# A change to a kernel

A Trainium2 kernel in raw Bass. Each change is traced through the code before it is run; then its result is given, and at the end why.

## The inputs

From the reference program:

~~~python
D_MODEL = 2048
BATCH = 1
SEQ = 256
DEPTH = 2
DIFF_HEADS = 6
DIFF_HD = 64
DIFF_VD = 2 * DIFF_HD
GLA_HEADS = 4
GLA_DK = 64
GLA_DV = 128
GLA_GATE_RANK = 16
GLA_TAU = 16.0
GLA_CHUNK = 64
MLA_HEADS = 6
MLA_Q_RANK = 512
MLA_KV_RANK = 256
MLA_NOPE = 128
MLA_ROPE = 64
MLA_VD = 128
ROPE_THETA = 10000.0
D_FF = 5632
Q_BLOCK = 128
EPS = 1e-6
IN_SPLIT_SIZES = (
    DIFF_HEADS * 2 * DIFF_HD,
    DIFF_HEADS * 2 * DIFF_HD,
    DIFF_HEADS * DIFF_VD,
    GLA_HEADS * GLA_DK,
    GLA_HEADS * GLA_DK,
    GLA_HEADS * GLA_DV,
    GLA_GATE_RANK,
    GLA_HEADS * GLA_DV,
    MLA_Q_RANK,
    MLA_KV_RANK,
    MLA_ROPE,
)
IN_COLS = sum(IN_SPLIT_SIZES)
MIX_WIDTH = DIFF_HEADS * DIFF_VD + GLA_HEADS * GLA_DV + MLA_HEADS * MLA_VD
kernel_name = "hybrid_diffattn_gla_mla_parallel_heads"
_drawn_inputs = setup_inputs
def setup_inputs(seed: int = 0) -> dict:
    key = jax.random.key(seed)
    ks = jax.random.split(key, 24)
    f32 = jnp.float32
    def w(k, shape, fan_in):
        return jax.random.normal(k, shape, f32) * (fan_in ** -0.5)
    def gain(k, shape):
        return 1.0 + 0.02 * jax.random.normal(k, shape, f32)
    return {
        "x": jax.random.normal(ks[0], (BATCH, SEQ, D_MODEL), f32),
        "positions": jnp.broadcast_to(jnp.arange(SEQ, dtype=jnp.int32), (BATCH, SEQ)),
        "attn_norm": gain(ks[1], (DEPTH, D_MODEL)),
        "w_in": w(ks[2], (DEPTH, D_MODEL, IN_COLS), D_MODEL),
        "diff_lambda_q1": 0.1 * jax.random.normal(ks[3], (DEPTH, DIFF_HD), f32),
        "diff_lambda_k1": 0.1 * jax.random.normal(ks[4], (DEPTH, DIFF_HD), f32),
        "diff_lambda_q2": 0.1 * jax.random.normal(ks[5], (DEPTH, DIFF_HD), f32),
        "diff_lambda_k2": 0.1 * jax.random.normal(ks[6], (DEPTH, DIFF_HD), f32),
        "diff_subln": gain(ks[7], (DEPTH, DIFF_VD)),
        "gla_gate_w": w(ks[8], (DEPTH, GLA_GATE_RANK, GLA_HEADS * GLA_DK), GLA_GATE_RANK),
        "gla_gate_b": 0.01 * jax.random.normal(ks[9], (DEPTH, GLA_HEADS * GLA_DK), f32),
        "gla_norm": gain(ks[10], (DEPTH, GLA_DV)),
        "mla_q_norm": gain(ks[11], (DEPTH, MLA_Q_RANK)),
        "mla_w_q_b": w(ks[12], (DEPTH, MLA_Q_RANK, MLA_HEADS * (MLA_NOPE + MLA_ROPE)), MLA_Q_RANK),
        "mla_kv_norm": gain(ks[13], (DEPTH, MLA_KV_RANK)),
        "mla_w_kv_b": w(ks[14], (DEPTH, MLA_KV_RANK, MLA_HEADS * (MLA_NOPE + MLA_VD)), MLA_KV_RANK),
        "w_out": w(ks[15], (DEPTH, MIX_WIDTH, D_MODEL), MIX_WIDTH),
        "ffn_norm": gain(ks[16], (DEPTH, D_MODEL)),
        "w_gate": w(ks[17], (DEPTH, D_MODEL, D_FF), D_MODEL),
        "w_up": w(ks[18], (DEPTH, D_MODEL, D_FF), D_MODEL),
        "w_down": w(ks[19], (DEPTH, D_FF, D_MODEL), D_FF),
        "final_norm": gain(ks[20], (D_MODEL,)),
    }
def setup_inputs(seed=0):
    import zlib
    import numpy as np
    out = dict(_drawn_inputs(seed))
    spreads = {}
    factors = {'diff_subln': 4.107,
     'gla_gate_b': 8.0,
     'gla_norm': 6.468,
     'mla_q_norm': 8.0,
     'mla_kv_norm': 8.0,
     'ffn_norm': 2.921,
     'final_norm': 2.873}
    for name, (base, spread) in spreads.items():
        noise = np.random.default_rng([zlib.crc32(name.encode()), seed]).standard_normal(out[name].shape)
        drawn = base * np.exp(spread * noise) if base else spread * noise
        out[name] = __import__('jax').numpy.asarray(drawn.astype(out[name].dtype))
    for name, factor in factors.items():
        out[name] = (out[name] * factor).astype(out[name].dtype)
    return out
~~~

## The kernel

This version passes the check below. Parts that the changes do not touch are left out, as marked.

~~~python
from contextlib import ExitStack
import numpy as np
import concourse.bass as bass
from concourse import mybir
F32 = mybir.dt.float32
F32R = mybir.dt.float32r
U8 = mybir.dt.uint8
I32 = mybir.dt.int32
ALU = mybir.AluOpType
ACT = mybir.ActivationFunctionType
AX = mybir.AxisListType
P = 128
D_MODEL, SEQ, DEPTH = 2048, 256, 2
# ... lines 14 to 16 left out
ROPE_THETA, D_FF, EPS = 10000.0, 5632, 1e-6
NT = SEQ // P
KT = D_MODEL // P
FT = D_FF // P
NCH = 512
FF_CHUNKS = D_FF // NCH
LEAD = 3
# ... lines 24 to 36 left out
LATE = [(part + g * G3, G3) for g in range(2) for part in (0, DIFF_QK)] + [(2 * DIFF_QK + g * G3, G3) for g in range(2)]
# ... lines 38 to 43 left out
U_FF = U_OUT + 4 * (D_MODEL // NCH)
BODY = 8 + D_MODEL // NCH
U_SECOND = U_FF + 8
U_BODY = U_SECOND + BODY
FIRST_SET = 1
LOOP_FROM = 2
U_PEEL = U_BODY + BODY * (FF_CHUNKS - 1 - LOOP_FROM)
# ... lines 51 to 57 stand in the diff
R_OUT = R_LATE + len(LATE) // 2
R_FF = R_OUT + 2
OUT_KT = [[6, 7, 8, 9], [10, 11, 12, 13], [14, 15, 0, 1], [2, 3, 4, 5]]
LEVELS = [64, 32, 16, 8, 4, 2, 1, 0]
N_LEVELS = 1 + len(LEVELS)
# ... lines 63 to 71 left out
def last_unit(c):
    if c < len(EARLY):
        return max(n for n, (chunk, _) in enumerate(EARLY_UNITS) if chunk == c)
# ... lines 75 to 138 left out
def bank_rounds():
    used = {b: 0 for b in (4, 5, 6, 7)}
    of = {}
    def take(layer, key, banks):
        of[layer, key] = {}
        for b in banks:
            of[layer, key][b] = used[b]
            used[b] += 1
    for layer in range(DEPTH):
# ... lines 148 to 184 left out
SET_CHUNKS = FF_CHUNKS - FIRST_SET
SETS = (0, 3, 4, 6)
PAIRS = (1, 2, 5, 7)
K_SET = len(SETS)
SECOND_SETS, SECOND_PAIRS = (3, 4, 6), (0, 1, 2, 5, 7)
SECOND_TILES = (8, 9), (10, 11), (12, 13), (3, 7), (14, 15)
N_SETS = len(SECOND_SETS) + K_SET * (FF_CHUNKS - LOOP_FROM)
DOWN_BANKS = (4, 6), (5, 7), (0, 1), (2, 3)
TURN_BANKS = 4, 6
# ... lines 194 to 198 left out
def program(nc, x, positions, w_in, w_q_b, w_kv_b, w_out, w_gate, w_up, w_down, gate_w, gains, rows,
            final_norm, consts, levels, causal, out):
    with ExitStack() as ctx:
        def sem(name):
            return ctx.enter_context(nc.semaphore(name))
# ... lines 204 to 212 left out
        def arena(name, shape, dt, word):
            return place(name, shape, dt, arena_at + 4 * word)
# ... lines 215 to 238 left out
        cross = arena("cross", [P, 2, 2, P], F32, A_CROSS)
        gate_z = arena("gate_z", [P, 2, SEQ], F32, A_ATT)
        gate_e = arena("gate_e", [P, 2, SEQ], F32, A_ATT + 2 * SEQ)
        lam_prod = arena("lam_prod", [P, 2 * DIFF_HD], F32, A_CROSS)
        ones = arena("ones", [P, SEQ], F32, A_CROSS)
# ... lines 244 to 251 stand in the diff
        kept = [arena(f"kept{i}", [P, NCH], F32, 32 * SEQ + NCH * i) for i in range(5)]
        sums = [arena(f"sums{i}", [P, 3, NCH], F32, 42 * SEQ + 3 * NCH * i) for i in range(3)]
        sums_lo = [arena(f"sums_lo{i}", [P, 3, NCH], F32R, 42 * SEQ + 3 * NCH * i) for i in range(3)]
        sums_hi = [arena(f"sums_hi{i}", [P, 3, NCH], F32R, 60 * SEQ + 3 * NCH * i) for i in range(3)]
        x_whole = arena("x_whole", [P, 2 * K_SET, SEQ], F32, 60 * SEQ)
# ... lines 257 to 273 left out
        resid = sb("resid", [P, NT, D_MODEL], F32)
# ... lines 275 to 295 left out
        bank = [ctx.enter_context(nc.psum_tensor(f"bank{i}", [P, NCH], F32)) for i in range(8)]
        full = [sem(f"full{s}") for s in range(4)]
        first_in = [sem(f"first_in{k}") for k in range(len(PIECES))]
        warm_made = sem("warm_made")
        first_hi, first_lo = sem("first_hi"), sem("first_lo")
        full_x, hi_made_x, lo_made_x = sem("full_x"), sem("hi_made_x"), sem("lo_made_x")
        hi_made = [sem(f"hi_made{s}") for s in range(4)]
        lo_made = [sem(f"lo_made{s}") for s in range(4)]
        used = [sem(f"used{s}") for s in range(4)]
        acc_out_act = [sem(f"acc_out_act{p}") for p in range(2)]
        acc_out_vec = [sem(f"acc_out_vec{p}") for p in range(2)]
        bank_full = {b: sem(f"bank_full{b}") for b in (4, 5, 6, 7)}
        bank_free = {b: sem(f"bank_free{b}") for b in (4, 5, 6, 7)}
        setup_in, rows_in, halves_made = sem("setup_in"), sem("rows_in"), sem("halves_made")
        consts_in, masks_in, masks_made = sem("consts_in"), sem("masks_in"), sem("masks_made")
        x_in = [sem(f"x_in{c}") for c in range(4)]
# ... lines 312 to 317 stand in the diff
        m_squared, qa_scaled = sem("m_squared"), sem("qa_scaled")
        qa_hi_made = sem("qa_hi_made")
        roped, krt_cleared = sem("roped"), sem("krt_cleared")
        gate_neg, gate_ln, gate_silu = sem("gate_neg"), sem("gate_ln"), sem("gate_silu")
        span_made, decay_made, level_made = sem("span_made"), sem("decay_made"), sem("level_made")
        gla_mixed, diff_mixed = sem("gla_mixed"), sem("diff_mixed")
        masked, exped, probs_made = sem("masked"), sem("exped"), sem("probs_made")
        sums_inverted = sem("sums_inverted")
        lam_dot, lam_exp = sem("lam_dot"), sem("lam_exp")
        silu_made, act_made = sem("silu_made"), sem("act_made")
        turned, ft_hi_made, ft_lo_made = sem("turned"), sem("ft_hi_made"), sem("ft_lo_made")
        xs_raw, xs_hi_made, xs_made = sem("xs_raw"), sem("xs_hi_made"), sem("xs_made")
        sum_chain, sums_made, raw_hi_made = sem("sum_chain"), sem("sums_made"), sem("raw_hi_made")
        first_kept, combined, combine_chain = sem("first_kept"), sem("combined"), sem("combine_chain")
        gate_made, up_made = sem("gate_made"), sem("up_made")
        positions_made, angles, waves = sem("positions_made"), sem("angles"), sem("waves")
        act_chain, vec_chain = sem("act_chain"), sem("vec_chain")
        stored = sem("stored")
# ... lines 336 to 353 left out
        def in_set(n):
            return U_SECOND <= n < U_LAST and (n - U_SECOND) % BODY in sets_of(n)
        def sums_of(n):
            return sets_of(n).index((n - U_SECOND) % BODY) % 3
        def set_index(n):
            q = sets_of(n).index((n - U_SECOND) % BODY)
# ... lines 360 to 372 left out
        def _(sp):
            def load_x(c):
                part = slice(c * NCH, (c + 1) * NCH)
                sp.dma_start(resid[:, :, part], x[:, part].rearrange("(t p) d -> p t d", p=P)).then_inc(x_in[c], 16)
# ... lines 377 to 384 left out
            def load(quad, n, sources, second_first=False):
# ... lines 386 to 388 left out
                sp.wait_ge(used[s], quad + 1)
# ... lines 390 to 395 left out
            def halves_of(w, layer, kts, col, cols):
                kts = list(kts)
                cut = (len(kts) + 1) // 2
                return [w[layer, part[0] * P:(part[-1] + 1) * P, bass.ds(col, cols)] for part in (kts[:cut], kts[cut:])]
            for layer in range(DEPTH):
                def quad(n):
                    return layer * QUADS + n // 4
# ... lines 403 to 425 left out
                for pair in range(2):
                    for i in range(8):
                        n = U_OUT + 8 * pair + i
                        load(quad(n), n, [part for kts in (OUT_KT[i // 2][:2], OUT_KT[i // 2][2:])
                                          for part in [w_out[layer, kts[0] * P:(kts[1] + 1) * P,
                                                             bass.ds((2 * pair + i % 2) * NCH, NCH)]]])
                def load_gate_up(n0, turn, f):
# ... lines 433 to 441 left out
                def load_sets(n0, turn, f):
                    for i in range(8):
                        n = n0 + i
                        s = n % 4
                        sp.wait_ge(used[s], quad(n) + turn + 1)
# ... lines 447 to 473 left out
            sp.wait_ge(act_made, DEPTH * FF_CHUNKS * NT)
# ... lines 475 to 483 left out
        def _(pe):
# ... lines 485 to 488 left out
            for layer in range(DEPTH):
                def need(s, per_layer, k):
                    pe.wait_ge(s, layer * per_layer + k)
# ... lines 492 to 502 left out
                def unit(n, kts, parity, operand, first, last, turn=0, norm=None, midway=()):
# ... lines 504 to 506 left out
                    if not opening:
                        pe.wait_ge(lo_made[s], made(layer * QUADS + n // 4, n) + turn)
# ... lines 509 to 540 left out
                    mm.then_inc(used[s], 1)
# ... lines 542 to 553 left out
                def norm_turn(which, rounds, at=None):
                    at = layer if at is None else at
                    for r in rounds:
                        if at == 0 and which == "norm1":
                            pe.wait_ge(x_in[r // 2], 16)
                        else:
                            pe.wait_ge(x_added, at * X_ADDS + NT * (r // 2 + 1) + (ADDS if which == "norm2" else 0))
# ... lines 561 to 577 left out
                def mla_unit(h, kv):
# ... lines 579 to 583 left out
                    pe.wait_ge(lo_made[s], made(layer * QUADS + n // 4, n))
# ... lines 585 to 604 left out
                    mm.then_inc(used[s], 1)
# ... lines 606 to 669 left out
                def diff_turn(i):
                    g, part = i // 2, i % 2
                    projected_by_now(7 + i)
                    for b, heads in ((6, (0, 1)), (7, (2,))):
                        ps = bank_taken(("diff_turn", i), b)
                        for k, h in enumerate(heads):
                            for t in range(NT):
                                col = part * DIFF_QK + (3 * g + h) * P
# ... lines 678 to 784 left out
                def ff_turn(f, banks):
                    pe.wait_ge(act_made, layer * (FF_CHUNKS * NT) + NT * f + NT)
                    for half, b in enumerate(banks):
                        for i in range(2):
                            for t in range(NT):
                                j = 2 * half + i
                                mm = transpose(bank[b][:, i * SEQ + t * P:i * SEQ + (t + 1) * P],
                                               act_sb[:, t, j * P:(j + 1) * P])
                        mm.then_inc(turned, 1)
# ... lines 794 to 800 stand in the diff
                            acc_taken(half, R_FF)
                        else:
                            pe.wait_ge((silu_made, act_made)[half], layer * (FF_CHUNKS * NT) + NT * f)
                        for u in range(4):
                            unit(n0 + 4 * half + u, range(4 * u, 4 * u + 4), half, normed, u == 0, u == 3,
                                 norm="norm2" if n0 == U_FF and half == 0 else None)
                            if n0 == U_FF and half == 0 and u == 0:
                                norm_turn("norm2", range(KT // 4, KT // 2))
                            if half == 0 and u == 1 and n0 != U_FF:
                                ff_turn(f - 1, TURN_BANKS)
# ... lines 811 to 818 left out
                def set_unit(n, q, f, turn, first, last, own=False):
                    s = n % 4
                    pe.wait_ge(lo_made[s], made(layer * QUADS + n // 4, n) + turn)
# ... lines 822 to 826 left out
                    if first:
                        pe.wait_ge(act_made, layer * (FF_CHUNKS * NT) + NT * f)
                        added(f - 2, 4)
                    product(7, mixed_x[0], summed[1], first or own, last)
                    product(5, mixed_x[2], summed[0], first or own, last)
                    if first:
                        added(f - 2, 6)
                    product(0, token(0, q), raw[0], first, False)
                    product(1, mixed_x[3], raw[2], first, False)
                    if first:
                        added(f - 2, 8)
# ... lines 838 to 841 left out
                    product(6, mixed_x[1], raw[3], first or own, last).then_inc(used[s], 1)
                def pair_unit(n, kts, turn, start, stop, by_token=False):
                    s = n % 4
                    pe.wait_ge(lo_made[s], made(layer * QUADS + n // 4, n) + turn)
                    order = [(i, t) for t in range(NT) for i in range(2)] if by_token else \
                            [(i, t) for i in range(2) for t in range(NT)]
                    for i, t in order:
                        if by_token and (i, t) == (0, 1):
                            pe.wait_ge(act_made, layer * (FF_CHUNKS * NT) + NT)
                        for part in range(2):
                            mm = product(2 * t + part, token(t, kts[i]),
                                         (blocks(w_hi[s])[:, 2 * part + i, :], blocks(w_lo[s])[:, 2 * part + i, :]),
                                         i == 0 and start[2 * t + part], stop and i == 1)
                    mm.then_inc(used[s], 1)
                def gate_up_sets(f, n0, turn=0):
                    for i in range(8):
                        if i in SETS:
                            set_unit(n0 + i, SETS.index(i), f, turn, SETS.index(i) == 0, SETS.index(i) == K_SET - 1)
                        else:
                            m = PAIRS.index(i)
                            pair_unit(n0 + i, (2 * K_SET + 2 * m, 2 * K_SET + 2 * m + 1), turn,
                                      [False] * 3 + [m == 0], m == len(PAIRS) - 1)
                def gate_up_second():
                    n0 = U_SECOND
                    for i in range(8):
                        if i == 0:
                            pe.wait_ge(silu_made, layer * (FF_CHUNKS * NT) + NT)
# ... lines 869 to 874 left out
                        if i == 1:
                            ff_turn(0, TURN_BANKS)
                def down(f, c, n0, turn=0, after_set=True):
# ... lines 878 to 885 left out
                    elif c == 2:
                        if after_set:
                            pe.wait_ge(up_made, layer * SET_CHUNKS + f + 2 - FIRST_SET)
                        else:
                            pe.wait_ge(act_made, layer * (FF_CHUNKS * NT) + NT * (f + 2))
                    n = n0 + c
                    s = n % 4
                    pe.wait_ge(lo_made[s], made(layer * QUADS + n // 4, n) + turn)
                    for k in range(4):
                        for t in range(NT):
                            mm = product(DOWN_BANKS[c][t], tuple(x[0][:, k, t * P:(t + 1) * P] for x in (f_hi, f_lo)),
                                         (blocks(w_hi[s])[:, k, :], blocks(w_lo[s])[:, k, :]), k == 0, k == 3)
                    mm.then_inc(used[s], 1)
                def last_down(f):
                    hidden_in(f)
                    last = layer == DEPTH - 1
                    for t, c in LAST_ORDER[last]:
# ... lines 903 to 908 left out
                        else:
                            pe.wait_ge(lo_made[s], made(layer * QUADS + n // 4, n))
                        b, adds = LAST_BANK[last][t, c]
                        added(f - 1, adds)
                        for k in range(4):
                            mm = product(b, tuple(x[1][:, k, t * P:(t + 1) * P] for x in (f_hi, f_lo)),
# ... lines 915 to 921 stand in the diff
                for c in range(4):
                    down(0, c, U_SECOND + 8)
                added(0, 2)
                ff_turn(1, TURN_BANKS)
                with pe.Fori(LOOP_FROM, FF_CHUNKS - 1) as f:
# ... lines 927 to 929 left out
                    added(f - 1, 2)
                    ff_turn(f, TURN_BANKS)
                gate_up_sets(FF_CHUNKS - 1, U_PEEL)
                for c in range(4):
                    down(FF_CHUNKS - 2, c, U_PEEL + 8)
                    if c == 2:
                        added(FF_CHUNKS - 2, 2)
                        ff_turn(FF_CHUNKS - 1, TURN_BANKS)
                last_down(FF_CHUNKS - 1)
        @block.scalar
        def _(act):
# ... lines 941 to 948 left out
            act.activation(warm[:, :], halves[:, 0:1], ACT.Copy)
            def round_unit(quad, n):
# ... lines 951 to 953 left out
                act.activation(w_hi[s][:, 0:kts * cols], stage[s][:, 0:kts * cols], ACT.Copy).then_inc(hi_made[s], 1)
            def round_first(i):
                n, k, m = PIECES[i]
                part = slice(k * NCH, (k + m) * NCH)
                act.wait_ge(first_in[i], 16)
                act.activation(w_hi[n][:, part], stage[n][:, part], ACT.Copy).then_inc(first_hi, 1)
            for layer in range(DEPTH):
                count[0] = 0
                def need(s, per_layer, k):
                    act.wait_ge(s, layer * per_layer + k)
# ... lines 964 to 966 left out
                def complete(n):
                    need(used[n % 4], QUADS, n // 4 + 2)
                def gain(i):
                    return gain_sb[:, layer, i:i + 1]
                def square(t, c, added, nth):
                    need(x_added, X_ADDS, added)
                    need(squared, 2 * ADDS, nth)
                    act.activation(junk[:, :], resid[:, t, c * NCH:(c + 1) * NCH], ACT.Square,
# ... lines 975 to 978 left out
                def norm_hi(which, rounds, at):
                    g0 = G_ATTN if which == "norm1" else G_FFN
                    for r in rounds:
                        b = norm_bank(at, which, r)
                        act.wait_ge(bank_full[b], ROUND[at, (which, r)][b] + 1)
                        for i in range(2):
                            kt = 2 * r + i
                            act.activation(xt_hi[:, kt, :], bank[b][:, i * SEQ:(i + 1) * SEQ], ACT.Copy,
                                           scale=gain_sb[:, at, g0 + kt:g0 + kt + 1]).then_inc(xt_hi_made, 1)
                def opening():
# ... lines 989 to 995 left out
                    for c in range(4):
# ... lines 997 to 1003 left out
                        for t in range(NT):
# ... lines 1005 to 1007 left out
                            act.activation(junk[:, :], resid[:, t, c * NCH:(c + 1) * NCH], ACT.Square,
# ... lines 1009 to 1013 left out
                def norm2():
                    for r in range(KT // 2):
                        if r in (KT // 4, KT // 4 + 2):
                            n = U_FF + (r - KT // 4) // 2 + 1
                            round_unit(layer * QUADS + n // 4, n)
                        norm_hi("norm2", [r], layer)
                    squares_of(3, ADDS)
                def evac(c):
# ... lines 1022 to 1025 left out
                    act.activation(projected(0, col, cols), bank[2 * (c % 2)][:, 0:cols], ACT.Copy, scale=rstd_x[:, 0:1])\
# ... lines 1027 to 1052 left out
                def gla_turn(_):
                    ps = bank_in(("gla_turn", 0), 6)
                    act.activation(grt[:, :], ps[0:GLA_RANK, 0:SEQ], ACT.Copy).then_inc(bank_free[6], 1)
# ... lines 1056 to 1073 left out
                def rope_turn(_):
                    ps = bank_in(("rope_turn", 0), 4)
                    act.activation(qrt[:, 0:2, :].rearrange("p a b -> p (a b)"), ps[:, :], ACT.Copy)\
# ... lines 1077 to 1079 left out
                    act.activation(krt[0:64, 0, :], ps[0:64, SEQ:2 * SEQ], ACT.Copy)
                    act.activation(krt[64:128, 1, :], ps[64:128, SEQ:2 * SEQ], ACT.Copy)
                    act.activation(qrt[:, 2, :], ps[:, 0:SEQ], ACT.Copy).then_inc(bank_free[5], 1)
                def diff_turn(i):
                    dst = dkt if i % 2 else dqt
                    ps = bank_in(("diff_turn", i), 6)
                    act.activation(dst[:, 0:2, :].rearrange("p a b -> p (a b)"), ps[:, :], ACT.Copy)\
                       .then_inc(bank_free[6], 1)
                def head_exp(j):
# ... lines 1089 to 1093 left out
                    for branch in range(1 if j < MLA_HEADS else 2):
                        for t in range(NT):
                            k = 4 * (j % 2) + 2 * branch + t
                            part = e_of(j)[branch][:, t * P:t * P + (t + 1) * P]
                            last = act.activation(part, part, ACT.Exp, bias=nmx[:, k:k + 1], scale=scale,
                                                  accum_out=esum[:, k:k + 1])
                    last.then_inc(exped, 1)
                def head_turn(j):
                    ps = bank_in(("head_turn", j), 4)
                    act.activation(pt[PT_OF[j]][:, :], ps[:, 0:3 * P], ACT.Copy).then_inc(bank_free[4], 1)
                def mix_turn(kt0):
                    ps = bank_in(("mix_turn", kt0), mix_bank(kt0))
                    hi, _, at = mixed(kt0)
                    act.activation(hi[:, at:at + 2, :].rearrange("p a b -> p (a b)"), ps[:, :], ACT.Copy)\
# ... lines 1108 to 1115 left out
                for n in range(U_FF):
# ... lines 1117 to 1123 left out
                    if (1 if layer == 0 else 0) <= n < U_FF - LEAD + 1:
                        round_unit(layer * QUADS + (n + LEAD) // 4, n + LEAD)
                    if n >= U_OUT and (n - U_OUT) % 8 >= 6 and n < U_FF - 1:
                        squares_of(2 * ((n - U_OUT) // 8) + (n - U_OUT) % 2, ADDS)
                norm2()
                def ff_turn(f, banks, to):
                    for half, b in enumerate(banks):
                        act.wait_ge(turned, layer * (2 * FF_CHUNKS) + 2 * f + half + 1)
                        dst = f_hi[to][:, 2 * half:2 * half + 2, :].rearrange("p a b -> p (a b)")
                        act.activation(dst, bank[b][:, :], ACT.Copy).then_inc(ft_hi_made, 1)
                def prepare(n, turn=0, sets=0, between=None):
                    quad = layer * QUADS + n // 4 + turn
                    if not in_set(n):
                        round_unit(quad, n)
                        if between:
                            between()
                        return
                    s = n % 4
                    act.wait_ge(full[s], made(quad, n) * 32)
                    act.activation(w_hi[s][:, 0:3 * NCH], stage[s][:, 0:3 * NCH], ACT.Copy).then_inc(raw_hi_made, 1)
                    if between:
                        between()
                    act.wait_ge(sums_made, layer * N_SETS + set_index(n) + 1 + sets)
                    act.activation(w_hi[s][:, 3 * NCH:], stage[s][:, 3 * NCH:], ACT.Copy)
                    act.activation(sums_hi[sums_of(n)][:, :, :], sums[sums_of(n)][:, :, :], ACT.Copy).then_inc(hi_made[s], 1)
                def gate_up(f, n0):
                    for i in range(8):
                        prepare(n0 + i + LEAD)
                        if i == 1 and n0 != U_FF:
                            ff_turn(f - 1, TURN_BANKS, 0)
                        if i == 3:
                            if n0 == U_FF:
                                need(rstd_made, len(POW), POW["norm2"] + 1)
                            act.wait_ge(used[3], layer * QUADS + (n0 + 3) // 4 + 2)
# ... lines 1158 to 1160 left out
                        if i == 5 and n0 == U_FF:
                            act.wait_ge(xs_raw, layer + 1)
                            act.activation(xs_hi[:, :, :, :], xs[:, :, :, :], ACT.Copy).then_inc(xs_hi_made, 1)
                def gate_up_sets(f, n0, turn=0, sets=0):
                    for i in range(8):
                        if i == SETS[-1] + 1:
                            act.wait_ge(used[SETS[-1] % 4], layer * QUADS + (n0 + SETS[-1]) // 4 + 2 + turn)
                            act.activation(kept[0][:, :], bank[4][:, :], ACT.Copy).then_inc(first_kept, 1)
                        prepare(n0 + i + LEAD, turn, sets)
                        if n0 == U_SECOND and i == 1:
                            ff_turn(0, TURN_BANKS, 0)
                def silus(f):
                    for t in range(NT):
# ... lines 1174 to 1185 stand in the diff
                with act.Fori(LOOP_FROM, FF_CHUNKS - 1) as f:
                    gate_up_sets(f, U_BODY, 3 * f - 3 * LOOP_FROM, K_SET * f - K_SET * LOOP_FROM)
                    down(f - 1, U_BODY + 8, 3 * f - 3 * LOOP_FROM, K_SET * f - K_SET * LOOP_FROM)
                gate_up_sets(FF_CHUNKS - 1, U_PEEL)
# ... lines 1190 to 1201 stand in the diff
                        round_unit(layer * QUADS + n // 4, n)
                        if c >= 2:
                            norm_hi("norm1", range(2 * c - 4, 2 * c - 2), layer + 1)
                        if c < 3:
                            for t in range(NT):
                                square(t, c, X_ADDS + NT * c + t + 1, 2 * ADDS + NT * c + t)
                    continue
                for t in range(NT):
                    for c in range(4):
                        square(t, c, X_ADDS + 4 * t + c + 1, 2 * ADDS + 4 * t + c)
                    act.wait_ge(rstd_made, DEPTH * len(POW) + t + 1)
                    for i in range(2):
                        act.wait_ge(gain_taken, 2 * t + i + 1)
                        cols = slice((2 + i) * NCH, (3 + i) * NCH)
                        act.activation(xn[:, t, cols], xn[:, t, cols], ACT.Copy, scale=rstd_x[:, t:t + 1])\
# ... lines 1217 to 1219 left out
        def _(pool):
# ... lines 1221 to 1224 left out
            for layer in range(DEPTH):
                def need(s, per_layer, k):
                    pool.wait_ge(s, layer * per_layer + k)
# ... lines 1228 to 1231 left out
                for n in range(U_FF):
                    for name, arg in HOOKS.get(n, []):
# ... lines 1234 to 1236 left out
                            power("gla", 8)
                        if name == "rope_turn":
                            need(span_made, N_LEVELS - 1, N_LEVELS - 1)
                            pool.memset(krt[64:128, 0, :], 0.0)
                            pool.memset(krt[0:64, 1, :], 0.0).then_inc(krt_cleared, 1)
# ... lines 1242 to 1247 stand in the diff
        @block.vector
        def _(vec):
            count = [0]
            def rest_of_unit(quad, n):
                s = n % 4
# ... lines 1253 to 1257 left out
            for i, free in enumerate([*used, *bank_free.values()]):
                vec.memset(mx[:, i:i + 1], 0.0).then_inc(free, 1)
            def rest_of_first(i):
                n, k, m = PIECES[i]
                part = slice(k * NCH, (k + m) * NCH)
                vec.wait_ge(first_hi, i + 1)
                vec.tensor_tensor(w_lo[n][:, part], stage[n][:, part], w_hi[n][:, part].bitcast(F32), ALU.subtract)\
                   .then_inc(first_lo, 1)
            for layer in range(DEPTH):
                count[0] = 0
                def need(s, per_layer, k):
                    vec.wait_ge(s, layer * per_layer + k)
# ... lines 1270 to 1280 left out
                def complete(n):
                    need(used[n % 4], QUADS, n // 4 + 2)
# ... lines 1283 to 1286 left out
                def scaled(n, width, of):
                    vec.tensor_scalar(ms[:, 0:n], of, 1.0 / width, EPS, ALU.mult, ALU.add).then_inc(ms_made, 1)
# ... lines 1289 to 1300 left out
                def mean_square(seen):
                    need(squared, 2 * ADDS, ADDS * seen + ADDS)
                    link(vec.tensor_reduce(ms[:, 0:NT], ssq[:, :, :], AX.X, ALU.add))
                    scaled(NT, D_MODEL, ms[:, 0:NT])
                def opening():
# ... lines 1306 to 1311 left out
                    for c in range(4):
# ... lines 1313 to 1320 left out
                        vec.memset(esum[:, c:c + 1], 1.0).then_inc(x_added, NT)
# ... lines 1322 to 1325 left out
                def norm2():
                    for r in range(KT // 2):
                        if r in (KT // 4, KT // 4 + 2):
                            n = U_FF + (r - KT // 4) // 2 + 1
                            rest_of_unit(layer * QUADS + n // 4, n)
# ... lines 1331 to 1340 left out
                def angles_made(_):
                    inv = k_sb[:, K_INV:K_INV + 32]
                    for t in range(NT):
                        ang, turns = sin_sb[:, t, 0, :], cos_sb[:, t, 0, :]
                        link(vec.tensor_scalar(ang, inv, pos_f[:, t:t + 1], None, ALU.mult))
                        link(vec.tensor_scalar(turns, ang, 1.0 / (2 * np.pi), ROUNDER, ALU.mult, ALU.add))
                        link(vec.tensor_scalar(turns, turns, ROUNDER, None, ALU.subtract))
                        for part in TWO_PI:
                            link(vec.scalar_tensor_tensor(ang, turns, -part, ang, ALU.mult, ALU.add))
                        link(vec.tensor_scalar(ang, ang, 3.1415925, -3.1415925, ALU.min, ALU.max))
                        link(vec.scalar_tensor_tensor(turns, ang, -1.0, ang, ALU.mult, ALU.min))
                        vec.tensor_scalar(turns, turns, float(np.pi / 2), None, ALU.add).then_inc(angles, 1)
                def qa_rms(_):
                    need(m_squared, 4, 4)
                    vec.tensor_scalar(ms[:, 0:2], m_ss[:, 0:2], 1.0 / MLA_Q_RANK, EPS, ALU.mult, ALU.add)
                    vec.tensor_scalar(ms[:, 2:4], m_ss[:, 2:4], 1.0 / MLA_KV_RANK, EPS, ALU.mult, ALU.add)\
# ... lines 1357 to 1572 left out
                def add_to_resid(c, parity, n):
                    complete(n)
                    for t in range(NT):
                        part = resid[:, t, c * NCH:(c + 1) * NCH]
                        vec.tensor_tensor(part, bank[2 * parity + t][:, :], part, ALU.add)\
                           .then_inc(x_added, 1)
                if layer == 0:
                    opening()
                for n in range(U_FF):
# ... lines 1582 to 1591 left out
                    if (1 if layer == 0 else 0) <= n < U_FF - LEAD + 1:
                        rest_of_unit(layer * QUADS + (n + LEAD) // 4, n + LEAD)
                norm2()
                def ff_turn(f, banks, to):
                    for half, b in enumerate(banks):
                        vec.wait_ge(turned, layer * (2 * FF_CHUNKS) + 2 * f + half + 1)
                        vec.wait_ge(ft_hi_made, layer * (2 * FF_CHUNKS) + 2 * f + half + 1)
                        at = slice(2 * half, 2 * half + 2)
                        vec.tensor_tensor(f_lo[to][:, at, :].rearrange("p a b -> p (a b)"), bank[b][:, :],
                                          f_hi[to][:, at, :].rearrange("p a b -> p (a b)").bitcast(F32), ALU.subtract)\
                           .then_inc(ft_lo_made, 1)
                def prepare(n, turn=0, sets=0, between=None):
                    quad = layer * QUADS + n // 4 + turn
                    if not in_set(n):
                        if between:
                            between()
                        rest_of_unit(quad, n)
                        return
                    s = n % 4
                    k = layer * N_SETS + set_index(n) + sets
                    w, x = stage[s][:, :].rearrange("p (b n) -> p b n", b=4), sums[sums_of(n)]
                    vec.wait_ge(full[s], made(quad, n) * 32)
                    vec.tensor_tensor(x[:, 0:2, :], w[:, 1:3, :], w[:, 3:4, :].to_broadcast([P, 2, NCH]), ALU.add)\
                       .then_inc(sum_chain, 1)
                    vec.wait_ge(sum_chain, 2 * k + 1)
                    vec.tensor_tensor(w[:, 3, :], x[:, 0, :], w[:, 2, :], ALU.add).then_inc(sum_chain, 1)
                    vec.wait_ge(sum_chain, 2 * k + 2)
                    vec.tensor_tensor(x[:, 2, :], w[:, 3, :], w[:, 0, :], ALU.add).then_inc(sums_made, 1)
                    if between:
                        between()
                    vec.wait_ge(sums_made, k + 1)
                    vec.wait_ge(raw_hi_made, k + 1)
                    vec.tensor_tensor(w_lo[s][:, 0:3 * NCH], stage[s][:, 0:3 * NCH], w_hi[s][:, 0:3 * NCH].bitcast(F32),
                                      ALU.subtract)
                    vec.wait_ge(hi_made[s], made(quad, n))
                    vec.tensor_tensor(w_lo[s][:, 3 * NCH:], stage[s][:, 3 * NCH:], w_hi[s][:, 3 * NCH:].bitcast(F32),
                                      ALU.subtract)
                    vec.tensor_tensor(sums_lo[sums_of(n)][:, :, :], x[:, :, :], sums_hi[sums_of(n)][:, :, :].bitcast(F32),
                                      ALU.subtract).then_inc(lo_made[s], 1)
                def mixed_tokens():
                    link(vec.tensor_tensor(x_whole[:, :, :], xt_hi[:, 0:2 * K_SET, :].bitcast(F32),
                                           xt_lo[:, 0:2 * K_SET, :].bitcast(F32), ALU.add))
                    part = {(t, h): x_whole[:, K_SET * h:K_SET * (h + 1), t * P:(t + 1) * P]
                            for t in range(NT) for h in range(2)}
                    link(vec.tensor_tensor(xs[:, 0, :, :], part[1, 1], part[0, 1], ALU.subtract))
                    link(vec.tensor_tensor(xs[:, 1, :, :], part[1, 0], xs[:, 0, :, :], ALU.subtract))
                    vec.tensor_tensor(xs[:, 2, :, :], part[1, 1], part[1, 0], ALU.subtract)
                    vec.tensor_tensor(xs[:, 3, :, :], part[0, 0], xs[:, 1, :, :], ALU.subtract).then_inc(xs_raw, 1)
                def gate_up(f, n0):
                    for i in range(8):
                        if i < 7:
                            prepare(n0 + i + LEAD)
# ... lines 1644 to 1650 left out
                        if i == 7:
                            need(rstd_made, len(POW), POW["norm2"] + 1)
                            vec.wait_ge(used[3], layer * QUADS + (n0 + 7) // 4 + 2)
                            for t in range(NT):
                                vec.wait_ge(silu_made, layer * (FF_CHUNKS * NT) + f * NT + t + 1)
# ... lines 1656 to 1658 left out
                            prepare(n0 + i + LEAD)
                def combine(f, n0, turn):
                    k = layer * SET_CHUNKS + f - FIRST_SET
                    vec.wait_ge(used[SETS[-1] % 4], layer * QUADS + (n0 + SETS[-1]) // 4 + 2 + turn)
# ... lines 1663 to 1666 left out
                    vec.tensor_tensor(gate1[:, :], bank[7][:, :], both[:, :], ALU.add).then_inc(combine_chain, 1)
                    vec.tensor_tensor(up0[:, :], bank[5][:, :], both[:, :], ALU.add)
                    vec.wait_ge(combine_chain, k + 1)
                    vec.tensor_tensor(up1[:, :], bank[5][:, :], gate1[:, :], ALU.add).then_inc(combined, 1)
                def activate(f, n0, turn):
                    k = layer * SET_CHUNKS + f - FIRST_SET
                    vec.wait_ge(used[3], layer * QUADS + (n0 + 7) // 4 + 2 + turn)
                    vec.wait_ge(combined, 2 * k + 2)
                    vec.tensor_tensor(kept[0][:, :], bank[0][:, :], kept[0][:, :], ALU.add).then_inc(gate_made, 1)
                    vec.tensor_tensor(kept[2][:, :], bank[2][:, :], kept[2][:, :], ALU.subtract).then_inc(gate_made, 1)
                    vec.tensor_tensor(kept[3][:, :], bank[1][:, :], kept[3][:, :], ALU.add)
                    vec.tensor_tensor(kept[4][:, :], bank[3][:, :], kept[4][:, :], ALU.add).then_inc(up_made, 1)
                    vec.wait_ge(up_made, k + 1)
                    for t in range(NT):
                        vec.wait_ge(silu_made, layer * (FF_CHUNKS * NT) + f * NT + t + 1)
                        vec.scalar_tensor_tensor(act_sb[:, t, :], kept[3 + t][:, :], rstd_x[:, t:t + 1], act_sb[:, t, :],
                                                 ALU.mult, ALU.mult).then_inc(act_made, 1)
                def gate_up_sets(f, n0, turn=0, sets=0):
                    for i in range(8):
                        if i == SETS[-1] + 1:
                            combine(f, n0, turn)
# ... lines 1688 to 1709 stand in the diff
                        need(down_made, 4, c + 1)
                    else:
                        complete(n)
                    part = resid[:, t, c * NCH:(c + 1) * NCH]
                    vec.tensor_tensor(part, bank[LAST_BANK[layer == DEPTH - 1][t, c][0]][:, :], part, ALU.add)\
                       .then_inc(x_added, 1)
                def last_down():
                    for c in range(4):
# ... lines 1718 to 1721 left out
                        n = U_LAST + c + LEAD
                        rest_of_unit(layer * QUADS + n // 4, n)
                def gained(t, c):
                    cols = slice(c * NCH, (c + 1) * NCH)
                    vec.wait_ge(x_added, DEPTH * X_ADDS + 4 * t + c + 1)
                    vec.tensor_tensor(xn[:, t, cols], resid[:, t, cols], last_gain[:, cols], ALU.mult).then_inc(gain_taken, 1)
                def finish(t):
                    vec.wait_ge(squared, 2 * ADDS * DEPTH + 4 * t + 4)
                    vec.tensor_reduce(ms[:, t:t + 1], ssq[:, t, :], AX.X, ALU.add).then_inc(vec_chain, 1)
                    vec.wait_ge(vec_chain, DEPTH * VEC_LINKS + t + 1)
                    vec.tensor_scalar(ms[:, t:t + 1], ms[:, t:t + 1], 1.0 / D_MODEL, EPS, ALU.mult, ALU.add)\
                       .then_inc(ms_made, 1)
                    vec.wait_ge(rstd_made, DEPTH * len(POW) + t + 1)
                    for c in range(2):
                        cols = slice(c * NCH, (c + 1) * NCH)
                        vec.scalar_tensor_tensor(xn[:, t, cols], resid[:, t, cols], rstd_x[:, t:t + 1], last_gain[:, cols],
# ... lines 1738 to 1747 left out
                gate_up_sets(1, U_SECOND)
                down(0, U_SECOND + 8)
                with vec.Fori(LOOP_FROM, FF_CHUNKS - 1) as f:
                    gate_up_sets(f, U_BODY, 3 * f - 3 * LOOP_FROM, K_SET * f - K_SET * LOOP_FROM)
                    down(f - 1, U_BODY + 8, 3 * f - 3 * LOOP_FROM, K_SET * f - K_SET * LOOP_FROM)
                gate_up_sets(FF_CHUNKS - 1, U_PEEL)
# ... lines 1754 to 1761 stand in the diff
                           .then_inc(lo_made_x, 1)
# ... lines 1763 to 1770 stand in the diff
                else:
                    finish_down()
def build(nc, shapes):
    aps = {name: nc.dram_tensor(f"in_{name}", shape, dt, kind="ExternalInput").ap() for name, (shape, dt) in shapes.items()}
    out = nc.dram_tensor("out_0_dram", (SEQ, D_MODEL), F32, kind="ExternalOutput").ap()
# ... lines 1776 to 1785 left out
    for layer in range(DEPTH):
# ... lines 1787 to 1814 left out
~~~

## The check

Each version is built for the chip and then run in the instruction-level simulator with its race detector on. The run must end, and the outputs must be finite and agree with the reference within bounds. A version can fail by a data race, a semaphore race, a deadlock, NaN or inf, wrong values, a read of memory that it has not written, or a refusal by the build. The simulator fills memory that was never written with NaN and refuses most reads of bytes that still belong to an earlier tile.

## Change 1, to the kernel above

~~~diff
--- before.py
+++ after.py
@@ -51,7 +51,8 @@
 U_LAST = U_PEEL + BODY
 UNITS = U_LAST + D_MODEL // NCH
 ADDS = NT * (D_MODEL // NCH)
-X_ADDS = ADDS * (1 + FF_CHUNKS)
+X_ADDS = 2 * ADDS
+COPIES = ADDS * (FF_CHUNKS - 1)
 QUADS = UNITS // 4
 R_MLA = len(EARLY) // 2
 R_LATE = R_MLA + MLA_PAIRS
@@ -244,8 +245,9 @@
         e = [arena(f"e{i}", [P, 3 * P], F32, at) for i, at in enumerate((A_E1, A_E2, A_ATT, A_ATT + 3 * P))]
         pt = [arena(f"pt{i}", [P, 3 * P], F32, at) for i, at in enumerate((A_PT, A_KL, A_KL + 3 * P))]
         xn = arena("xn", [P, NT, D_MODEL], F32, 16 * SEQ)
-        f_hi = [arena(f"f_hi{i}", [P, 4, SEQ], F32R, 4 * SEQ * (2 * i)) for i in range(2)]
-        f_lo = [arena(f"f_lo{i}", [P, 4, SEQ], F32R, 4 * SEQ * (2 * i + 1)) for i in range(2)]
+        f_hi = [arena(f"f_hi{i}", [P, 4, SEQ], F32R, 42 * SEQ * i) for i in range(2)]
+        f_lo = [arena(f"f_lo{i}", [P, 4, SEQ], F32R, 4 * SEQ + 42 * SEQ * i) for i in range(2)]
+        part_sum = [arena(f"part_sum{i}", [P, NCH], F32, 8 * SEQ + NCH * i) for i in range(4)]
         xs_hi = arena("xs_hi", [P, 4, K_SET, P], F32R, 16 * SEQ)
         xs_lo = arena("xs_lo", [P, 4, K_SET, P], F32R, 24 * SEQ)
         xs = arena("xs", [P, 4, K_SET, P], F32, 24 * SEQ)
@@ -312,6 +314,8 @@
         squared = sem("squared")
         x_added = sem("x_added")
         down_made = sem("down_made")
+        part_out = sem("part_out")
+        part_added = [sem(f"part_added{i}") for i in range(4)]
         ms_made, rstd_made = sem("ms_made"), sem("rstd_made")
         xn_act, xn_vec, gain_taken = sem("xn_act"), sem("xn_vec"), sem("gain_taken")
         xt_hi_made = sem("xt_hi_made")
@@ -794,7 +798,7 @@
                 def hidden_in(f):
                     pe.wait_ge(ft_lo_made, layer * (2 * FF_CHUNKS) + 2 * f + 2)
                 def added(f, n):
-                    pe.wait_ge(x_added, layer * X_ADDS + 2 * ADDS + f * ADDS + n)
+                    pe.wait_ge(part_out, layer * COPIES + f * ADDS + n)
                 def gate_up(f, n0):
                     for half in range(2):
                         if n0 == U_FF:
@@ -915,7 +919,7 @@
                                          (blocks(hi)[:, k, :], blocks(lo)[:, k, :]), k == 0, k == 3)
                         mm.then_inc(used[s] if t else down_made, 1)
                         if not last and t == 1 and c >= 2:
-                            added(f, 4)
+                            need(x_added, X_ADDS, 2 * ADDS + 4)
                             norm_turn("norm1", range(2 * c - 4, 2 * c - 2), layer + 1)
                 gate_up(0, U_FF)
                 gate_up_second()
@@ -1174,12 +1178,25 @@
                         act.wait_ge(gate_made, layer * (SET_CHUNKS * NT) + NT * (f - FIRST_SET) + t + 1)
                         act.activation(act_sb[:, t, :], kept[2 * t][:, :], ACT.Silu, scale=rstd_x[:, t:t + 1])\
                            .then_inc(silu_made, 1)
+                def copy_out(c, n0, chunk, turn=0):
+                    n = n0 + c
+                    act.wait_ge(used[n % 4], layer * QUADS + n // 4 + 2 + turn)
+                    for t in range(NT):
+                        i = c % 2 * 2 + t
+                        before = 16 * (2 * layer * (FF_CHUNKS - 1)) + chunk * 32 + c // 2 * 16
+                        if not (layer == 0 and n0 == U_SECOND + 8 and c < 2):
+                            act.wait_ge(part_added[i], before)
+                        act.activation(part_sum[i][:, :], bank[DOWN_BANKS[c][t]][:, :], ACT.Copy).then_inc(part_out, 1)
                 def down(f, n0, turn=0, sets=0, after_set=True):
+                    def between():
+                        copy_out(3, n0, f, turn)
+                        ff_turn(f + 1, TURN_BANKS, 0)
                     for c in range(4):
                         if c == 0 and after_set:
                             silus(f + 1)
-                        prepare(n0 + c + LEAD, turn, sets,
-                                (lambda: ff_turn(f + 1, TURN_BANKS, 0)) if c == 3 else None)
+                        if c:
+                            copy_out(c - 1, n0, f, turn)
+                        prepare(n0 + c + LEAD, turn, sets, between if c == 3 else None)
                 gate_up(0, U_FF)
                 gate_up_sets(1, U_SECOND)
                 down(0, U_SECOND + 8)
@@ -1190,12 +1207,15 @@
                 for c in range(4):
                     if c == 0:
                         silus(FF_CHUNKS - 1)
+                    else:
+                        copy_out(c - 1, U_PEEL + 8, FF_CHUNKS - 2)
                     if c == 1 and layer == DEPTH - 1:
                         act.wait_ge(full_x, 32)
                         act.activation(w_hi_x[:, :], stage_x[:, :], ACT.Copy).then_inc(hi_made_x, 1)
                     prepare(U_PEEL + 8 + c + LEAD)
                     if c == 2:
                         ff_turn(FF_CHUNKS - 1, TURN_BANKS, 1)
+                copy_out(3, U_PEEL + 8, FF_CHUNKS - 2)
                 if layer < DEPTH - 1:
                     for c in range(4):
                         n = U_LAST + c + LEAD
@@ -1242,6 +1262,15 @@
                         if name == "diff_rms":
                             power(f"diff{arg}", 6)
                 power("norm2", NT, rstd_x)
+                def add_part(f, c):
+                    for t in range(NT):
+                        i = c % 2 * 2 + t
+                        pool.wait_ge(part_out, layer * COPIES + f * ADDS + NT * c + t + 1)
+                        pool.dma_start(resid[:, t, c * NCH:(c + 1) * NCH], part_sum[i][:, :], accum_op=ALU.add)\
+                            .then_inc(part_added[i], 16)
+                for f in range(FF_CHUNKS - 1):
+                    for c in range(4):
+                        add_part(f, c)
             for t in range(NT):
                 pool.wait_ge(ms_made, DEPTH * len(POW) + t + 1)
                 pool.tensor_tensor(rstd_x[:, t:t + 1], ms[:, t:t + 1], halves[:, t:t + 1], ALU.pow).then_inc(rstd_made, 1)
@@ -1688,22 +1717,12 @@
                         prepare(n0 + i + LEAD, turn, sets)
                         if n0 == U_SECOND and i == 1:
                             ff_turn(0, TURN_BANKS, 0)
-                def add_down(c, n0, turn=0):
-                    n = n0 + c
-                    vec.wait_ge(used[n % 4], layer * QUADS + n // 4 + 2 + turn)
-                    for t in range(NT):
-                        part = resid[:, t, c * NCH:(c + 1) * NCH]
-                        vec.tensor_tensor(part, bank[DOWN_BANKS[c][t]][:, :], part, ALU.add).then_inc(x_added, 1)
                 def down(f, n0, turn=0, sets=0, after_set=True):
-                    def between():
-                        add_down(3, n0, turn)
-                        ff_turn(f + 1, TURN_BANKS, 0)
                     for c in range(4):
                         if c == 0 and after_set:
                             activate(f + 1, n0 - 8, turn)
-                        if c:
-                            add_down(c - 1, n0, turn)
-                        prepare(n0 + c + LEAD, turn, sets, between if c == 3 else None)
+                        prepare(n0 + c + LEAD, turn, sets,
+                                (lambda: ff_turn(f + 1, TURN_BANKS, 0)) if c == 3 else None)
                 def add_last(t, c):
                     n = U_LAST + c
                     if t == 0:
@@ -1754,8 +1773,6 @@
                 for c in range(4):
                     if c == 0:
                         activate(FF_CHUNKS - 1, U_PEEL, 0)
-                    else:
-                        add_down(c - 1, U_PEEL + 8)
                     if c == 1 and layer == DEPTH - 1:
                         vec.wait_ge(hi_made_x, 1)
                         vec.tensor_tensor(w_lo_x[:, :], stage_x[:, :], w_hi_x[:, :].bitcast(F32), ALU.subtract)\
@@ -1763,8 +1780,8 @@
                     if c == 3:
                         ff_turn(FF_CHUNKS - 1, TURN_BANKS, 1)
                     prepare(U_PEEL + 8 + c + LEAD)
-                add_down(3, U_PEEL + 8)
-                vec.wait_ge(x_added, layer * X_ADDS + X_ADDS)
+                for i in range(4):
+                    vec.wait_ge(part_added[i], 32 * (layer + 1) * (FF_CHUNKS - 1))
                 assert count[0] == VEC_LINKS, count[0]
                 if layer < DEPTH - 1:
                     last_down()
~~~

### Trace

1. Hunks in order.
- Constants: `X_ADDS` goes from `ADDS * (1 + FF_CHUNKS)` to `2 * ADDS`, and `COPIES` is new. With NT=2, D_MODEL/NCH=4 and FF_CHUNKS=11, ADDS=8, X_ADDS goes 96 to 16, and COPIES=80.
- Arena: `f_hi[1]` and `f_lo[1]` move to 42..46 and 46..50 (units of SEQ words). `part_sum[0..3]` takes 8..16.
- Semaphores: `part_out` and four `part_added` are added.
- PE: `added` waits on `part_out`, and `last_down` waits on `need(x_added, X_ADDS, 2 * ADDS + 4)`.
- ScalarE: `copy_out` moves banks `DOWN_BANKS[c]` to `part_sum`; `down` and the peeled loop call it.
- GpSimd: `add_part` issues accumulating DMAs into `resid`.
- VectorE: `add_down` is removed, and a final wait covers all four `part_added`.

2. Count of `x_added`. Layer 0's `opening` gives four increments of NT, so 8. `add_to_resid` gives 8 more (16), and `add_last` 8 more (24). Layer 1 goes to 32 and then 40. Norm1 at layer 1 waits `at * X_ADDS + NT * (r // 2 + 1)`: 18 to 24, met by layer 0's last adds. Norm2 in layer 1 waits 16+8+2..8 = 26..32, which fits. The next-layer `square` waits 16+2c+t+1, so 17 upward, right after the 16. `gained` and the final `square` wait 32+4t+c+1, that is 33..40, which fits. The new `need` in `last_down` gives 20: the c=0 and c=1 last adds, as the old 100 did. All printed users agree.

3. Count of `part_out`. Chunks copied are 0 (`down(0, U_SECOND + 8)`), 1..8 in the loop (f=2..9, argument `f - 1`), and 9 in the peeled part. Each makes 4*2=8, so 80 per layer. Set units of chunk f wait `added(f - 2, 4/6/8)`; for f=2 that is 4, 6, 8. The order of copies is c=0 (banks 4,6), c=1 (5,7), c=2 (0,1), c=3 (2,3). Thus 4 frees 5,7 before `product(7` and `product(5`; 6 frees 0,1; 8 frees 2,3. `added(0, 2)` frees 4,6 for `ff_turn`. `last_down` waits `added(9, adds)`: 72+adds. The `LAST_BANK` table is left out, but chunk 9 supplies up to 80. An `adds` above 8 would have named the last chunk's own increments, and the separate wait of 4 on those in `last_down` suggests the table needs none.

4. Can `part_sum[i]` be overwritten while its DMA still reads? Index i = c%2*2+t, so c=0 and c=2 share slots 0,1. `before` for layer 0, chunk 0 is 0 at c=0 (skipped) and 16 at c=2; chunk 1 needs 32, then 48; chunk 9, c=2 needs 304. Layer 1 starts at 320, the total of layer 0 (10 chunks * 2 DMAs * 16). Each copy therefore waits for the slot's previous DMA to finish. It also means no two DMAs share one semaphore in flight, which is the hazard the Trainium skill's page DMA: Bandwidth & Descriptors describes for partial increments.

5. Do two accumulates touch the same bytes of `resid`? A pair (t,c) always maps to the same i. The DMA of chunk f+1 there follows the DMA of (f, c+2) or (f+1, c-2) on that slot, which itself was issued only after ScalarE saw the earlier one complete and raised `part_out`. The same skill page requires waiting on the earlier DMA's semaphore for accumulating DMAs, and this chain does. Different pairs cover different columns.

6. Is the first accumulate ordered after earlier users of `resid`? GpSimd passed `power("norm2", NT, rstd_x)`, which sits behind `mean_square` and so behind the wait on `squared`. The VectorE writes are behind PE's norm2 waits up to 16, and PE's turns precede unit U_SECOND+8, whose `used` the first `copy_out` awaits. At the end, `vec.wait_ge(part_added[i], 32 * (layer + 1) * (FF_CHUNKS - 1))` demands 320 and then 640 before `add_last` touches `resid`. PE's and ScalarE's later reads of `resid` wait `x_added`, so they follow.

7. Legality: accumulate is allowed only for DMAs issued from GpSimd, and this one is. Both sides are SBUF F32 with 512 contiguous elements on 128 partitions. ScalarE reads F32 PSUM and writes SBUF. The `accum_op` argument itself is not printed elsewhere; the Trainium skill does not say how it is spelled.

8. Which waits vanish with `add_down`? VectorE no longer waits on `used` of down units. Does `w_lo[s]` for unit n0+c+3 get overwritten while PE reads it for n0+c-1? In a set, `vec.wait_ge(full[s], ...)` follows an SP load that waited `used[s]`. Outside a set the wait in `rest_of_unit` is left out; the matching rounding on ScalarE feeds it through `hi_made`. For `sums[0]`, rewritten at c=1 for the next unit 0, the last reader is unit 6; `activate` at c=0 waits `used[3]` of unit 7, later on PE.

9. `f_lo[0]`, rewritten by `ff_turn(f + 1)`: PE issues that turn after all four `down(f, c)`, and PE's matmuls complete in order, so `turned` closes it.

10. Moved `f_hi[1]` / `f_lo[1]` lie on `sums[0]` (42..48) and `sums[1]` (48..54). They are written only by turn 10, in the peeled body. The last sets are units 0,3,4,6 of U_PEEL; the peeled down's prepares start at U_PEEL+11 and are not sets. PE read the sums before `turned`, and VectorE's `sums_lo` writes precede PE through `lo_made`. Names in left-out lines 257 to 273, the spare `stage_x` and `w_hi_x` perhaps among them, might share 42..50; this is not visible. VectorE reaches the next layer only after the last unit's `used`; ScalarE's projection copies follow PE.

11. `part_sum` at 8..16 is first written after U_SECOND+8, when attention units are over; 0..8 holds `f_hi[0]`, `f_lo[0]`, and 16 starts `xs_hi`. The left-out arena lines could matter here too, but the printed ones do not collide.

12. Deadlock? ScalarE at c=2 needs the c=0 DMAs; GpSimd has only `part_out` waits left and issues them. In the peeled part ScalarE does copy 0, copy 1, then waits `turned`; of the copies PE needs only `added(9, 2)`, already given. Copy 2 follows PE's c=2, and copy 3 follows c=3. PE's first reuse needing 8 waits for copy 3, which depends on no later PE work. In the loop, `between` does copy 3 before the turn, while PE needs count 2. No cycle.

13. Weighing: counts, slot reuse, bank release and `resid` ordering all close. The riskiest new access is the accumulating DMA on `resid`, closed by `act.wait_ge(part_added[i], before)` and the final VectorE wait. Remaining doubt is the unseen arena map around 42..50 and unseen uses of `x_added`. The forecast is a pass.

Verdict before the run: it passes the check (chance of passing: 76 in 100).

### Result

The version passed the check. It also gave the right result on a Trainium2 chip.

## Why change 1 passed

A near version failed with a data race:

~~~text
RaceCondition: Single-core race (core 0)
WRITE(xn_88) without proper synchronization with prior op READ(f_lo1_92) which is PE instruction #10437, but this WRITE is only synchronized with PE instructions through #10434.
Prior Instruction I-8790 :  PE Matmult out=[dt.float32@bank6_set:[[512, 128], [1, 512]]] in=[dt.float32r@w_hi_x_117_set:[[2048, 128], [1, 512]], dt.float32r@f_lo1_92_set:[[1024, 128], [1, 128]]] start_tensor_calc=False stop_tensor_calc=False tile_size=(128, 128) tile_position=(0, 0) 
[cut]
~~~

From that version to this one:

~~~diff
--- before.py
+++ after.py
@@ -246,6 +246,6 @@
         pt = [arena(f"pt{i}", [P, 3 * P], F32, at) for i, at in enumerate((A_PT, A_KL, A_KL + 3 * P))]
         xn = arena("xn", [P, NT, D_MODEL], F32, 16 * SEQ)
-        f_hi = [arena(f"f_hi{i}", [P, 4, SEQ], F32R, 16 * SEQ * i) for i in range(2)]
-        f_lo = [arena(f"f_lo{i}", [P, 4, SEQ], F32R, 4 * SEQ + 16 * SEQ * i) for i in range(2)]
+        f_hi = [arena(f"f_hi{i}", [P, 4, SEQ], F32R, 42 * SEQ * i) for i in range(2)]
+        f_lo = [arena(f"f_lo{i}", [P, 4, SEQ], F32R, 4 * SEQ + 42 * SEQ * i) for i in range(2)]
         part_sum = [arena(f"part_sum{i}", [P, NCH], F32, 8 * SEQ + NCH * i) for i in range(4)]
         xs_hi = arena("xs_hi", [P, 4, K_SET, P], F32R, 16 * SEQ)
~~~

It most easily breaks where `part_sum`, at 8 to 16 times SEQ words, evicts the second hidden tile. In the kernel before the change `f_hi[1]` and `f_lo[1]` lay at 8 to 12 and 12 to 16, ending where `xn` starts; `xn` covers 16 to 32.

The near version put them at 16 to 20 and 20 to 24 through `16 * SEQ * i`, inside `xn`. `last_down` reads them as `x[1]` for both tokens. In the last layer `gained` writes `xn` after waiting only for `DEPTH * X_ADDS + 4 * t + c + 1`, one finished addition. That proves earlier matmuls done, not the remaining ones. The message shows it: the `xn` write is synchronized through PE #10434, while #10437 reads `f_lo1` beside `w_hi_x`, the last layer's extra weights. The writer is likely `gained`; its instruction is cut off.

`42 * SEQ * i` puts the pair at 42 to 50, clear of `xn`, of `kept` (32 to 42) and of `sums_hi` (from 60). It shares bytes with `sums[0]` and `sums[1]`, and with the `sums_lo` tiles over the same words, whose last readers precede `turned`.

The deciding rule, from message and code: a write over bytes that PE reads needs a wait covering the last such read. The new accumulates into `resid` are separately ordered by `act.wait_ge(part_added[i], before)` and VectorE's final waits.

The trace in hindsight. The forecast was right. Step 10 decided the moved tiles' safety: the overlap with `sums` is real and `turned` orders it. It never compared the pair with `xn`, the neighbour that broke the near version. Steps 4 to 6 closed the accumulating DMA; 16, 32, 48, 304, 320 and 640 recount correctly, as do the `x_added` values 16, 24, 32 and 40.



Step 3 guessed about `LAST_BANK`, steps 6 and 8 lean partly on left-out `power` and `rest_of_unit`, and steps 10 and 11 left the unseen arena map open. The pass settles that map, `LAST_BANK` and `accum_op` for this run; the chip's result was right too.

To carry over. When a buffer is moved inside a hand-placed arena, list every name over its new words and check that each writer waits for the last reader, especially where one wait covers only a single finished output of a longer matmul sequence.
